# A change to a kernel

A Trainium2 kernel in raw Bass. Each change is traced through the code before it is run; then its result is given, and at the end why.

## The inputs

From the reference program:

~~~python
D_MODEL = 1024
BATCH = 1
SEQ = 128
DEPTH = 2
DEC_BATCH = 1
DEC_SEQ = 512
PAST_LEN = 128
GRID_W = 64
N_EVEN = (DEPTH + 1) // 2
N_ODD = DEPTH // 2
NA_HEADS = 8
NA_HEAD_DIM = 64
NA_ROWS = 8
NA_COLS = 16
MLA_HEADS = 8
MLA_Q_RANK = 384
MLA_KV_RANK = 256
MLA_NOPE_DIM = 64
MLA_ROPE_DIM = 32
MLA_V_DIM = 64
RET_HEADS = 4
RET_DK = D_MODEL // RET_HEADS
RET_DV = 2 * D_MODEL // RET_HEADS
RET_CHUNK = 128
FFN_DIM = ((8 * D_MODEL // 3 + 127) // 128) * 128
N_MOD = 9
Q_BLOCK = 128
ROPE_BASE = 10000.0
EPS = 1e-6
NA_WIDTH = NA_HEADS * NA_HEAD_DIM
MLA_OUT = MLA_HEADS * MLA_V_DIM
EVEN_IN = 3 * NA_WIDTH + MLA_Q_RANK + MLA_KV_RANK + MLA_ROPE_DIM
RET_IN = 2 * RET_HEADS * RET_DK + 3 * RET_HEADS * RET_DV
kernel_name = 'hybrid_diffusion_na_mla_retention_step'
_drawn_inputs = setup_inputs
def setup_inputs(seed: int = 0) -> dict:
    key = jax.random.key(seed)
    ks = iter(jax.random.split(key, 32))
    f32 = jnp.float32
    D = D_MODEL
    def nrm(shape, scale):
        return jax.random.normal(next(ks), shape, f32) * scale
    base_decay = jnp.log(1.0 - 2.0 ** (-5.0 - jnp.arange(RET_HEADS, dtype=f32)))
    return {
        'x_prompt': nrm((BATCH, SEQ, D), 1.0),
        'x_sample': nrm((DEC_BATCH, DEC_SEQ, D), 1.0),
        'c': nrm((DEC_BATCH, D), 1.0),
        'cache_na_k': nrm((DEC_BATCH, N_EVEN, PAST_LEN, NA_HEADS, NA_HEAD_DIM), 1.0),
        'cache_na_v': nrm((DEC_BATCH, N_EVEN, PAST_LEN, NA_HEADS, NA_HEAD_DIM), 1.0),
        'cache_mla_ckv': nrm((DEC_BATCH, N_EVEN, PAST_LEN, MLA_KV_RANK), 1.0),
        'cache_mla_krope': nrm((DEC_BATCH, N_EVEN, PAST_LEN, MLA_ROPE_DIM), 1.0),
        'state_ret': nrm((DEC_BATCH, N_ODD, 2, RET_HEADS, RET_DK, RET_DV), 0.5),
        'c_ctx': nrm((D,), 1.0),
        'norm_g': 1.0 + nrm((DEPTH, 3, D), 0.05),
        'ada_w': nrm((DEPTH, D, N_MOD * D), 0.5 * D ** -0.5),
        'ada_b': nrm((DEPTH, N_MOD * D), 0.02),
        'ffn_w13': nrm((DEPTH, 2, D, 2 * FFN_DIM), D ** -0.5),
        'ffn_w2': nrm((DEPTH, 2, FFN_DIM, D), FFN_DIM ** -0.5),
        'mix_w_in': nrm((N_EVEN, D, EVEN_IN), D ** -0.5),
        'mla_q_norm': 1.0 + nrm((N_EVEN, MLA_Q_RANK), 0.05),
        'mla_kv_norm': 1.0 + nrm((N_EVEN, MLA_KV_RANK), 0.05),
        'mla_w_uq': nrm((N_EVEN, MLA_Q_RANK, MLA_HEADS * (MLA_NOPE_DIM + MLA_ROPE_DIM)), MLA_Q_RANK ** -0.5),
        'mla_w_ukv': nrm((N_EVEN, MLA_KV_RANK, MLA_HEADS * (MLA_NOPE_DIM + MLA_V_DIM)), MLA_KV_RANK ** -0.5),
        'na_rpb': nrm((N_EVEN, NA_HEADS, 2 * NA_ROWS - 1, 2 * NA_COLS - 1), 0.05),
        'mix_w_out': nrm((N_EVEN, NA_WIDTH + MLA_OUT, D), (NA_WIDTH + MLA_OUT) ** -0.5),
        'ret_w_in': nrm((N_ODD, D, RET_IN), D ** -0.5),
        'ret_log_decay': base_decay[None, None, :] * (1.0 + nrm((N_ODD, 2, RET_HEADS), 0.1)),
        'ret_w_out': nrm((N_ODD, RET_HEADS * RET_DV, D), (RET_HEADS * RET_DV) ** -0.5),
        'final_norm_g': 1.0 + nrm((D,), 0.05),
    }
def setup_inputs(seed=0):
    import zlib
    import numpy as np
    out = dict(_drawn_inputs(seed))
    spreads = {}
    factors = {'cache_na_k': 3.336,
     'cache_mla_ckv': 6.46,
     'cache_mla_krope': 8.0,
     'mla_q_norm': 8.0,
     'na_rpb': 64.0}
    for name, (base, spread) in spreads.items():
        noise = np.random.default_rng([zlib.crc32(name.encode()), seed]).standard_normal(out[name].shape)
        drawn = base * np.exp(spread * noise) if base else spread * noise
        out[name] = __import__('jax').numpy.asarray(drawn.astype(out[name].dtype))
    for name, factor in factors.items():
        out[name] = (out[name] * factor).astype(out[name].dtype)
    return out
~~~

## The kernel

This version passes the check below. Parts that the changes do not touch are left out, as marked.

~~~python
import math
from contextlib import ExitStack
import numpy as np
import concourse.bass as bass
from concourse import mybir
D = 1024
P = 128
KD = D // P
NCTX, NLAT, PAST = 128, 512, 128
T = NCTX + NLAT
HT = T // 2
NT = T // P
GRID_W = 64
ROWS = NLAT // GRID_W
# ... lines 15 to 23 left out
RING = 4
LEAD = 2
BW = 1024
F0 = [sum(ROUNDS[:r]) for r in range(len(ROUNDS))]
PER = [BW // (nf * P) for nf in ROUNDS]
RB = [2 * F0[r] + sum(KD // per for per in PER[:r]) for r in range(len(ROUNDS))]
FFN_BLOCKS = 2 * FT + sum(KD // per for per in PER)
CLASSIC = (4, 2, 2, 2)
T_PAIR = (1, 0, 0, 0)
EM_BLOCKS = 31
# ... lines 34 to 40 stand in the diff
ADA_DN = [[6, 6, 6, 2], [6, 6, 6, 1], [6, 6, 4, 0], [0] * 4]
ADA_FFN = [sum(ADA_UP[q]) + ADA_GATE[q] + sum(ADA_DN[q]) for q in range(4)]
ADA_EM = 16
ADA_AT = [0, ADA_FFN[0] + ADA_EM, ADA_FFN[0] + ADA_EM + ADA_FFN[1]]
ADA_RET = ADA_AT[2] + ADA_FFN[2]
FFN_AT = [0, FFN_BLOCKS + EM_BLOCKS, 2 * FFN_BLOCKS + EM_BLOCKS,
          3 * FFN_BLOCKS + EM_BLOCKS + RH * RET_HEAD_BLOCKS]
EM_AT = FFN_BLOCKS
# ... lines 49 to 60 left out
NA_BIAS = {1: 0, 2: 320, 3: 320, 4: 704}
# ... lines 62 to 83 left out
def squared(nn, k, h=0):
# ... lines 85 to 87 left out
def summed(nn, k, h=0):
# ... lines 89 to 108 left out
def weight_slots(q, shift):
    last_use = {}
    for n in range(FFN_AT[q] - RING, FFN_AT[q]):
        for half in range(2):
            last_use[2 * ((n + shift) % RING) + half] = (n, ("block", n))
    slot, after = {}, {}
    at, turn = 2 * ((FFN_AT[q] + shift) % RING), FFN_AT[NFFN] + 1
    def take(key, halves):
        nonlocal at, turn
        used = [(at + i) % (2 * RING) for i in range(halves)]
# ... lines 119 to 134 left out
    return slot, after, (slot[("block", down_block(q, LAST, 0))] // 2 - down_block(q, LAST, 0)) % RING
# ... lines 136 to 160 left out
def build(nc, a):
# ... lines 162 to 164 left out
    with ctx:
# ... lines 166 to 178 left out
        x_cols, x = xs[:, 1:KD + 1, :], xs[:, 0:KD, :]
# ... lines 180 to 186 left out
        raw = place("raw", RING * BW).rearrange("p (r c) -> p r c", r=RING)
        w_at = cursor[0]
        w2s = place("w2s", RING * 2 * BW, at=w_at).rearrange("p (r s c) -> p r s c", r=RING, s=2)
        w2 = place("w2", RING * 2 * BW, f32r).rearrange("p (r s c) -> p r s c", r=RING, s=2)
        ident = place("ident", P)
        ones = place("ones", P)
        rope_mla = place("rope_mla", NLAT)
# ... lines 194 to 199 left out
        colmask = place("colmask", 80, at=base + BW // 2 * 4)
        rope_ret = place("rope_ret", 4 * 72).rearrange("p (a c) -> p a c", a=4)
        mod = place("mod", ADA_VECS * 16).rearrange("p (v m s) -> p v m s", v=ADA_VECS, m=KD)
        adab = place("adab", ADA_VECS * KD).rearrange("p (v m) -> p v m", v=ADA_VECS)
        gcol = place("gcol", 7 * KD).rearrange("p (n m) -> p n m", n=7)
        gq = place("gq", 8)
# ... lines 206 to 212 left out
        mhalf = place("mhalf", 16)
# ... lines 214 to 229 left out
        ada1f = place("ada1", ADA1 * BW, at=h_at).rearrange("p (b c) -> p b c", b=ADA1)
        ada1 = [ada1f[:, b:b + 2, :] for b in range(0, ADA1, 2)]
        assert h_at + ADA1 * BW * 4 <= e_h + 3 * 4 * 2 * HT * 4
# ... lines 233 to 244 left out
        acc = place("acc", 2 * BW, at=crow_at).rearrange("p (s c) -> p s c", s=2)
# ... lines 246 to 304 left out
        ps = ctx.enter_context(nc.psum_tensor("ps", [P, 8, 512], fp32))
# ... lines 306 to 311 left out
        names = {}
        def sem(name):
            names[name] = ctx.enter_context(nc.semaphore(name))
            return names[name]
        wt_load = [sem(f"wt_load{i}") for i in range(RING)]
        wt_hi, wt_lo = sem("wt_hi"), sem("wt_lo")
        wt_free = sem("wt_free")
        cc_ld, const_ld = sem("cc_ld"), sem("const_ld")
# ... lines 320 to 326 stand in the diff
        ada_rowc, crow_ld, crow_done = sem("ada_rowc"), sem("crow_ld"), sem("crow_done")
        silu_done = sem("silu_done")
        up_free = sem("up_free")
        g_hi = sem("g_hi")
        g_lo = sem("g_lo")
        x_upd = sem("x_upd")
        sq_done, sq_add, st_mm = sem("sq_done"), sem("sq_add"), sem("st_mm")
        x_h0, dn_half = sem("x_h0"), sem("dn_half")
# ... lines 335 to 378 left out
        def slot_of(n):
# ... lines 380 to 382 left out
            return (n + SHIFT[sum(down_block(q, LAST, 0) <= n for q in range(NFFN))]) % RING
        def done(n):
            return n + RING + 1
        def raw_of(kind, n):
            return raw[:, PLACE[(kind, n)] % RING, :]
        def loaded(engine, kind, n):
            at = PLACE[(kind, n)]
            engine.wait_ge(wt_load[at % RING], 16 * (at // RING + 1))
# ... lines 391 to 419 left out
            return raw_of("w", n)[:, half * 512:half * 512 + 512]
        def t_part(v, i):
            return e2[:, v, :, i, :]
        def t_value(v):
            return e2s[:, v, :, 1, :]
        def t_first(q):
            return 4 * sum(c < FT for c in CLASSIC[:q])
        def h_value(h, k):
# ... lines 428 to 433 stand in the diff
            return ps[:, (0, 2, 3)[g % 3], :] if g < NU else bank2(g % 2)
        def turned(g):
            return ps[:, 4 + g % 2, :] if g < NU else bank2(2)
        UNITS = [(h, b) for h in range(NAH) for b in (1, 2, 3, 4, 0)]
        NU = len(UNITS)
        STEPS = [(0, 0, False, True), (0, 1, False, True)]
        for c in range(4):
            STEPS += [(1 + c, 0, True, c < 3), (4 - c, 1, True, c < 3)]
        NSTEP = len(STEPS)
        Y_ORDER = sorted(((t, max(i for i, st in enumerate(STEPS) if st[0] == t)) for t in range(NT)),
                         key=lambda y: y[1])
        U_STEPS = [i for i, s in enumerate(STEPS) if s[3]]
# ... lines 446 to 460 stand in the diff
                        sp.wait_ge(wt_hi, m + 1)
                        sp.wait_ge(wt_lo, m + 1)
                    else:
                        sp.wait_ge(ada_op, worked(m))
                if kind == "w":
                    cols = block_cols(n)
                    sp.dma_start(raw[:, i % RING, 0:cols], a["ws"][n][:, 0:cols]).then_inc(wt_load[i % RING], 16)
                else:
                    sp.dma_start(raw[:, i % RING, :], a["ada"][2 * KD + n]).then_inc(wt_load[i % RING], 16)
            for h in range(2):
                for k in range(0, KD, 2):
                    sp.wait_ge(y_rdy, KD * h + k + 2)
                    sp.dma_start(a["yT"][:, k:k + 2, h * HT:(h + 1) * HT], ybuf[k // 2][:, :, h * HT:(h + 1) * HT]
                                 ).then_inc(out_done, 16)
            sp.wait_ge(out_done, 16 * (KD + 6))
            sp.wait_ge(r_sxout, 16 * 2 * RH)
        @block.gpsimd
        def _(pool):
            def add_square(nn, k, h):
# ... lines 480 to 484 left out
                pool.tensor_tensor(acc_sq, acc_sq, new_sq, ALU.add).then_inc(sq_add, 1)
            def half_pow(nn, h):
                pool.wait_ge(n_var, 2 * nn + h + 1)
                pool.tensor_tensor(nrs[0:ST, NS * h:NS * h + NS], nvar[0:ST, NS * h:NS * h + NS], mhalf[0:ST, 0:NS], ALU.pow
                                   ).then_inc(n_pow, 1)
            def norm_pow(nn):
                if nn:
                    for k in range(1, MH[nn]):
                        add_square(nn, k, None)
# ... lines 494 to 500 stand in the diff
                if nn:
                    low = nn < KD - 2
                    pool.wait_ge(n_diag, 2 * nn + 1)
                    for k in range(MH[nn] + 1, KD - 1):
                        add_square(nn, k, 1)
                    if low:
                        low_part(nn, 0, 1)
                    add_square(nn, KD - 1, 1)
# ... lines 509 to 520 left out
            def row_load(to):
                pool.dma_start(to.rearrange("p s c -> p (s c)"), a["crow"].to_broadcast([P, 2 * BW])
                               ).then_inc(crow_ld, 16)
            def condition_load(b):
                pool.wait_ge(ada_op, worked(b - 2))
                pool.dma_start(cond_of(b), a["ada"][2 * KD + b]).then_inc(cond_ld[b % 2], 16)
            def ffn_conditions(q):
                pool.wait_ge(h_hi, chunk(NORM_BEFORE[q], 1, KD - 1))
                ahead = 2 + sum(ADA_UP[q][0:T_PAIR[q]])
                for b in range(ADA_AT[q], ADA_AT[q] + ahead):
                    condition_load(b)
                t_lows(q)
                for b in range(ADA_AT[q] + ahead, ADA_AT[q] + ADA_FFN[q]):
                    condition_load(b)
            def t_lows(q):
# ... lines 536 to 545 stand in the diff
                    low_part(0, h, k)
            ffn_conditions(0)
            pool.wait_ge(wt_free, done(pair_block(0, LAST, ROUNDS[LAST] - 1) + 1))
            row_load(crow_em)
            for b in range(2):
                condition_load(ADA_FFN[0] + b)
            norm_pow(1)
            for b in range(2, ADA_EM):
                condition_load(ADA_FFN[0] + b)
            pool.wait_ge(e_var, 1)
            pool.tensor_tensor(nrs[:, 0:2 * NT], nvar[:, 0:2 * NT], mhalf[:, 0:2 * NT], ALU.pow).then_inc(e_pow, 1)
            pool.wait_ge(h_lo, 16)
            pool.wait_ge(h_odd, 16)
            steps = 0
            pool.wait_ge(ada_op, worked(ADA_FFN[0] + ADA_EM - 1))
            for buf in bias:
                for at, cols in ((NA_BIAS[1], 192), (NA_BIAS[2], 256), (NA_BIAS[4], 192)):
                    pool.memset(buf[:, at + cols:at + cols + PAST], 0.0)
# ... lines 564 to 569 stand in the diff
                        pool.wait_ge(bias_rdy, h)
                    rows_load(h + 1)
                if h >= 2:
                    pool.wait_ge(s_neg, 5 * (h - 2) + 4)
                pool.wait_ge(rows_ld[h % 2], 16 * (h // 2 + 1))
                r3 = rows[:, h % 2, :].rearrange("p (n r) -> p n r", r=ROWS)
                for b, n0, n1, m0 in ((1, 8, 32, 0), (2, 0, 32, 24), (4, 0, 24, 56)):
                    n = n1 - n0
                    dst = bias[h % 2][:, NA_BIAS[b]:NA_BIAS[b] + n * ROWS].rearrange("p (n r) -> p n r", r=ROWS)
                    ins = pool.tensor_tensor(dst, r3[:, n0:n1, :],
                                             colmask[:, m0:m0 + n].rearrange("p (n o) -> p n o", o=1)
                                             .to_broadcast([P, n, ROWS]), ALU.add)
                ins.then_inc(bias_rdy, 1)
            pool.wait_ge(em_kr, 1)
            pool.dma_start(rope_mla[64:128], a["rope_rows"]).then_inc(rope_ld, 16)
# ... lines 585 to 592 left out
            for hd in range(RH):
# ... lines 594 to 597 left out
                for i, (t, s, reads, makes) in enumerate(STEPS):
                    g = NSTEP * hd + i
                    if reads:
                        def q_decay(j, tt, ss):
# ... lines 602 to 608 left out
                            pool.tensor_tensor(rqd[:, j % 4, :, :], rq[:, :, tt * P:(tt + 1) * P],
                                               rtab[:, 2 + ss:3 + ss, :].to_broadcast([P, 2, P]),
# ... lines 611 to 620 left out
                    pool.tensor_tensor(hst[:, g % 2, 2:3], hst[:, g % 2, 0:1], mhalf[:, 0:1], ALU.pow
# ... lines 622 to 641 left out
        def _(act):
# ... lines 643 to 670 left out
            def norm_sq(k, nn, ready, h=None):
                if not nn:
                    act.wait_ge(x_ld[k // 2], 16)
# ... lines 674 to 681 left out
                dst, src = tmp_q[:, sq_slot(k), :], (x_cols if nn < 2 else x)[:, k, :]
                if h is not None:
                    dst, src = half_of(dst, h), half_of(src, h)
                act.activation(dst, src, ACT.Square).then_inc(sq_done, 1)
# ... lines 686 to 688 left out
                if not nn and h and k == 0:
                    split(2)
            def norm_tail(nn, ready, l, s, second=lambda: None, third=lambda: None):
                if nn:
                    second()
                    for k in range(MH[nn], KD - 1):
                        norm_sq(k, nn, ready, 1)
                        if k == 4:
# ... lines 697 to 702 stand in the diff
                                ins = act.activation(h_value(h, k)[:, c0 - h * HT:c1 - h * HT], tmp_u[:, k % 4, c0:c1],
                                                     ACT.Identity, bias=mod[:, NMOD * l + 3 * s, k, st:st + 1])
                            ins.then_inc(h_val, 1)
                            act.wait_ge(h_val, 16 * NORM_BEFORE.index(nn) + 8 * h + k + 1)
                            act.activation(half_of(h2[:, k, 0, :], h), h_value(h, k), ACT.Copy).then_inc(h_hi, 1)
                            after_chunk(nn, h, k, ready)
                            continue
                        odd = k % 2
                        for c0, c1, st in half_parts(h):
                            ins = act.activation(tmp_u[:, k % 4, c0:c1] if odd else h2[:, k, 0, c0:c1],
                                                 tmp_u[:, k % 4, c0:c1], ACT.Identity,
                                                 bias=mod[:, NMOD * l + 3 * s, k, st:st + 1])
# ... lines 715 to 819 left out
            def ffn(q):
# ... lines 821 to 840 left out
                for j in range(4):
                    if j == 2:
                        split(n0 + j + LEAD)
                    if j:
                        for m in (2 * j - 2, 2 * j - 1):
                            norm_sq(m, nn, xb, 0 if m >= MH[nn] else None)
                for m in (6, 7):
                    norm_sq(m, nn, xb, 0)
# ... lines 849 to 859 stand in the diff
                for k in range(MH[0], KD):
                    norm_sq(k, 0, 0, h)
            for j in range(2):
                act.wait_ge(ada_op, 16 * (j + 1))
                act.activation(acc[0:2, j, :], bank2(j)[0:2, :], ACT.Copy).then_inc(ada_rowc, 1)
# ... lines 865 to 871 stand in the diff
            split(n0 + 1 + LEAD, (n0 + 1 + LEAD) % RING)
            act.wait_ge(st_mm, 4)
            act.wait_ge(h_lo, 16)
            act.wait_ge(h_odd, 16)
            act.wait_ge(ada_op, worked(ADA_FFN[0] - 1))
            act.dma_start(ka[:, :, 0:PAST], a["cache_k"]).then_inc(em_ld, 16)
            act.dma_start(ckvr[:, :, 0:PAST], a["cache_ckv"]).then_inc(em_ld2, 16)
            for e in range(13):
                if e > 1:
                    split(n0 + e + LEAD, (n0 + e + LEAD) % RING)
# ... lines 882 to 887 left out
                else:
                    dst = cqr[:, e, :] if e < 3 else ckvr[:, e - 3, PAST:] if e < 5 else ka[:, e - 9, PAST:]
                    act.activation(dst, src, ACT.Copy).then_inc(em_ev, 1)
# ... lines 891 to 900 left out
            for j in range(5):
                split(n0 + 13 + j + LEAD, (n0 + 13 + j + LEAD) % RING)
# ... lines 903 to 905 left out
            act.dma_start(a["new_kr"], rope_mla[32:64, 0:P]).then_inc(out_done, 16)
# ... lines 907 to 982 left out
            for m in range(4):
                split(n0 + 18 + m + LEAD, (n0 + 18 + m + LEAD) % RING)
# ... lines 985 to 989 left out
            split(n0 + 22 + LEAD, (n0 + 22 + LEAD) % RING)
# ... lines 991 to 996 left out
            for p in range(4):
                n = n0 + 23 + p
                split(n + LEAD, (n + LEAD) % RING)
# ... lines 1000 to 1016 left out
            for j in range(4):
                n = n0 + 27 + j
                if j < 3:
                    split(n + LEAD, (n + LEAD) % RING)
# ... lines 1021 to 1025 left out
            norm_tail(2, EM_X + 8, 0, 2, lambda: split(FFN_AT[1] + 1, (FFN_AT[1] + 1) % RING),
                      lambda: split(FFN_AT[1] + LEAD, (FFN_AT[1] + LEAD) % RING))
            ffn(1)
            ffn(2)
            split(RET_AT + 1 + LEAD, (RET_AT + 1 + LEAD) % RING)
# ... lines 1031 to 1035 left out
            act.dma_start(lgd, a["decay"].rearrange("(o c) -> o c", o=1).to_broadcast([P, 8])).then_inc(r_ld, 16)
            def lead(n):
                split(n + LEAD, (n + LEAD) % RING)
# ... lines 1039 to 1104 left out
            norm_tail(5, RET_X + 8 * (RH - 1), 1, 2, lambda: split(FFN_AT[3] + 1, (FFN_AT[3] + 1) % RING),
                      lambda: split(FFN_AT[3] + LEAD, (FFN_AT[3] + LEAD) % RING))
# ... lines 1107 to 1109 left out
        def _(dve):
# ... lines 1111 to 1121 left out
            def ada_blocks(count, rows=crow):
                for b in range(turned_in[0], turned_in[0] + count):
                    j, k = 2 + b // KD, b % KD
                    if k == 0:
                        dve.wait_ge(ada_ev, j)
                    cond_loaded(dve, b)
                    for i, (c0, c1, row, to) in enumerate(((0, BW // 2, 0, 0), (BW // 2, BW, 0, 2), (0, BW, 1, 1))):
                        dve.wait_ge(ada_op, worked(b - 1) + i)
                        at = cond_of(b)[:, c0:c1]
                        dve.tensor_tensor_reduce(at if row else unused[b >= ADA_AT[1]], at, rows[:, row, c0:c1], 1.0, 0.0,
                                                 ALU.mult, ALU.add, acol[:, k, to:to + 1]).then_inc(ada_op, 1)
                    if k == KD - 1:
                        ada_out(j)
                turned_in[0] += count
            turned_in = [0]
            def ada_out(j):
                dve.wait_ge(ada_op, worked(KD * (j - 1) - 1))
# ... lines 1139 to 1150 stand in the diff
                                  nrs[:, first:first + NT].rearrange("p (t o) -> p t o", o=1).to_broadcast([P, NT, P]),
                                  ALU.mult).then_inc(diag_sem, 1)
            def half_var(nn, h):
                dve.wait_ge(st_mm, 2 * nn + h + 1)
                dve.tensor_scalar(nvar[0:ST, NS * h:NS * h + NS], ps[0:ST, 6 + h, 0:NS], 1.0 / D, EPS, ALU.mult, ALU.add
                                  ).then_inc(n_var, 1)
            def half_diag(nn, h):
                dve.wait_ge(n_pow, 2 * nn + h + 1)
                dve.tensor_tensor(hdiag[0:ST], ident[0:ST, 0:ST].rearrange("p (o c) -> p o c", o=1)
                                  .to_broadcast([ST, NS, ST]),
                                  nrs[0:ST, NS * h:NS * h + NS].rearrange("p (t o) -> p t o", o=1)
                                  .to_broadcast([ST, NS, ST]), ALU.mult).then_inc(n_diag, 1)
            def norm_scale(l, s):
                dve.wait_ge(ada_ev, NMOD * l + 3 * s + 2 if l or s else 1)
                link(dve.tensor_scalar(amul, mod[:, NMOD * l + 3 * s + 1], 1.0, None, ALU.add))
                link(dve.tensor_tensor(amul, amul, gcol[:, 3 * l + s, :].rearrange("p (m o) -> p m o", o=1)
                                       .to_broadcast([P, KD, 2]), ALU.mult))
            def half_lines(nn, h, l, s, after):
                xn = x_cols if nn < 2 else x
                dve.wait_ge(n_rb, 2 * nn + h + 1)
                for k in range(KD + 2):
                    if k < KD:
                        if k >= 4 and nn in NORM_BEFORE:
                            dve.wait_ge(h_val, 16 * NORM_BEFORE.index(nn) + 8 * h + k - 3)
                        elif k >= 4:
                            low_done(dve, nn, h, k - 4)
                        for c0, c1, st in half_parts(h):
                            ins = dve.scalar_tensor_tensor(tmp_u[:, k % 4, c0:c1], xn[:, k, c0:c1], amul[:, k, st:st + 1],
                                                           pair(2)[:, c0:c1], ALU.mult, ALU.mult)
                        ins.then_inc(n_u, 1)
                    if k >= 2 and k % 2 == 0:
                        dve.wait_ge(h_hi, chunk(nn, h, k - 2))
                        if nn in NORM_BEFORE:
                            ins = dve.tensor_tensor(half_of(h2[:, k - 2, 1, :], h), h_value(h, k - 2),
                                                    half_of(h2[:, k - 2, 0, :], h).bitcast(fp32), ALU.subtract)
                        for c0, c1, st in half_parts(h) if nn not in NORM_BEFORE else ():
                            ins = dve.scalar_tensor_tensor(h2[:, k - 2, 1, c0:c1], tmp_u[:, (k - 2) % 4, c0:c1],
                                                           mod[:, NMOD * l + 3 * s, k - 2, st:st + 1],
                                                           h2[:, k - 2, 0, c0:c1].bitcast(fp32), ALU.add, ALU.subtract)
                        ins.then_inc(h_lo, 1)
                    if k in after:
                        after[k]()
            def half_out(h, after):
                dve.wait_ge(n_rb, 12 + h + 1)
                for k in range(KD):
                    dve.scalar_tensor_tensor(half_of(ybuf[k // 2][:, k % 2, :], h), half_of(x[:, k, :], h),
                                             gcol[:, 6, k:k + 1], pair_half(2, h), ALU.mult, ALU.mult
# ... lines 1198 to 1200 left out
            def add_half(m, h, pr, g, count):
                xn = x_cols if count <= EM_X else x
                if count > 8:
                    dve.wait_ge(x_upd, count - 8)
                for c0, c1, st in half_parts(h):
                    ins = dve.scalar_tensor_tensor(xn[:, m, c0:c1], pair(pr)[:, c0:c1], g[:, m, st:st + 1],
                                                   xn[:, m, c0:c1], ALU.mult, ALU.add)
# ... lines 1208 to 1219 left out
            def add_to_x(m, pr, g, count):
                xn = x_cols if count <= EM_X else x
                if count > 8:
                    dve.wait_ge(x_upd, count - 8)
                for part, st in ((ctx_of, 0), (lat_of, 1)):
                    ins = dve.scalar_tensor_tensor(part(xn[:, m, :]), part(pair(pr)),
                                                   g[:, m, st:st + 1], part(xn[:, m, :]), ALU.mult, ALU.add)
                ins.then_inc(x_upd, 1)
            def add_by_rows(m, pr, g, count):
                dve.wait_ge(x_upd, count - 1)
                dve.scalar_tensor_tensor(ctx_of(x[:, m, :]), ctx_of(pair(pr)), g[:, m, 0:1], ctx_of(x_cols[:, m, :]),
                                         ALU.mult, ALU.add)
                dve.scalar_tensor_tensor(by_rows(lat_of(x[:, m, :])), by_columns(lat_of(pair(pr))), g[:, m, 1:2],
                                         by_columns(lat_of(x_cols[:, m, :])), ALU.mult, ALU.add).then_inc(x_upd, 1)
            def left_first_sum(q, f, n):
                loaded(dve, "w", n + 1)
                wait_slot(dve, q, product(q, f, 1))
                dve.tensor_tensor(left_value(q, f, 1), quarter(n + 1, 0), quarter(n + 1, 1), ALU.add).then_inc(left_sum, 1)
# ... lines 1238 to 1329 left out
            def second_value(sg, s):
                dve.wait_ge(p_copied, 2 * sg + 1)
                dve.wait_ge(left_free, 5 * sg + 3)
                dve.tensor_tensor(swu[:, s, :], swu[:, s, :], ps[:, 4 * s + 1, 0:HT], ALU.add).then_inc(u2_done, 1)
            def seven_products(q, r, u):
# ... lines 1335 to 1341 left out
                def third_value():
# ... lines 1343 to 1345 left out
                    dve.tensor_tensor(tmp_s[:, s, HT:T], u2, up2, ALU.add).then_inc(c12_done, 1)
                def fourth_value():
                    dve.wait_ge(p_copied, 2 * sg + 2)
                    dve.wait_ge(left_free, 5 * sg + 5)
                    dve.tensor_tensor(v, v, up3, ALU.add).then_inc(v_done, 1)
                first = f == CLASSIC[q]
                def first_half_out(f, n, s):
                    dve.wait_ge(wt_free, done(n + 1))
                    dve.tensor_tensor(tmp_g[:, s, 0:HT], swu[:, s, :], ps[:, 4 * s + 3, 0:HT], ALU.add
# ... lines 1355 to 1399 left out
                dve.tensor_tensor(tmp_g[:, s, HT:T], u2, v, ALU.add).then_inc(c22_done, 1)
# ... lines 1401 to 1415 left out
            def ffn(q, l, s):
                nn, n0, xb = NORM_AFTER[q], down_block(q, LAST, 0), FFN_X[q] + 8 * LAST
                for r, nf in enumerate(ROUNDS):
# ... lines 1419 to 1423 left out
                    if r == 0:
                        ada_blocks(ADA_GATE[q])
                        dve.wait_ge(ada_ev, NMOD * l + 3 * s + 3)
                        link(dve.tensor_scalar(gate, mod[:, NMOD * l + 3 * s + 2], 0.5, None, ALU.mult))
# ... lines 1428 to 1477 left out
                norm_tail(nn, add1, lambda: split(n0 + 3 + LEAD),
                          half_out if q == 3 else lambda h, after: half_lines(nn, h, *NORM_LS[q], after),
# ... lines 1480 to 1482 left out
            def last_projection(nn, n0, out_at, g, xb, l, s):
# ... lines 1484 to 1504 left out
                norm_tail(nn, add1, lambda: split(out_at + 3 + LEAD), lambda h, after: half_lines(nn, h, l, s, after),
                          lambda: split(out_at + 4 + LEAD))
            for c, s in enumerate([wt_free] * RING + [up_free] * 2 + [g_lo] * 2):
                dve.memset(rinv[:, c:c + 1] if c < 4 else rsum[:, c - 4:c - 3], 0.0).then_inc(s, 1)
            for k in range(1, MH[0]):
                dve.wait_ge(sq_done, squared(0, k))
                if k > 1:
                    dve.wait_ge(sq_add, summed(0, k) - 1)
                dve.tensor_tensor(tmp_q[:, 0, :], tmp_q[:, 0, :], tmp_q[:, sq_slot(k), :], ALU.add).then_inc(sq_add, 1)
            for h in range(2):
                for k in range(MH[0], KD):
                    dve.wait_ge(sq_done, squared(0, k, h))
                    dve.wait_ge(sq_add, summed(0, k, h) - 1)
# ... lines 1518 to 1524 stand in the diff
            norm_scale(0, 0)
            half_diag(0, 0)
            split(0)
# ... lines 1528 to 1535 stand in the diff
            split(n0 + 1 + LEAD)
            dve.wait_ge(crow_done, 2)
            ada_blocks(1, crow_em)
            for e in range(1, 12):
                if e > 1:
                    split(n0 + e + LEAD)
                    ada_blocks(2 if e <= KD else 1 if e < 10 else 0, crow_em)
                if e <= NAH:
                    h = e - 1
                    dve.memset(qz[h][64:128] if h % 2 == 0 else qz[h][0:64], 0.0)
            dve.wait_ge(ada_op, worked(ADA_FFN[0] + ADA_EM - 1))
            dve.memset(va_na[6][0:64], 0.0)
            dve.memset(va_na[7][64:128], 0.0).then_inc(pad_done, 1)
            dve.wait_ge(est_mm, 5)
            dve.tensor_scalar(nvar[:, 0:NT], ps[:, 6, 0:NT], 1.0 / QR, EPS, ALU.mult, ALU.add)
            dve.tensor_scalar(nvar[:, NT:2 * NT], ps[:, 6, 8:8 + NT], 1.0 / KVR, EPS, ALU.mult, ALU.add
# ... lines 1552 to 1557 stand in the diff
                                         ALU.mult, ALU.mult).then_inc(c_n, 1)
            rstd_diag(NT, 1, e_var, e_pow, e_diag, NT)
            split(n0 + 13 + LEAD)
            dve.wait_ge(wt_free, done(n0 + 13))
            dve.wait_ge(e_rb, 2)
            for j in range(2):
                dve.scalar_tensor_tensor(ckvr[:, j, PAST:], ckvr[:, j, PAST:], gq[:, 3 + j:4 + j],
                                         pair(3), ALU.mult, ALU.mult).then_inc(c_n, 1)
            pk = pair(EM_PAIR[13])
            dve.tensor_tensor(rope_tmp[0:32], lat_of(pk[96:128]), rope_mla[96:128], ALU.mult)
            link(dve.tensor_tensor(rope_mla[0:32], lat_of(pk[64:96]), rope_mla[64:96], ALU.mult))
            link(dve.tensor_tensor(rope_mla[0:32, :], rope_mla[0:32, :], rope_tmp[0:32, :], ALU.add))
            dve.tensor_copy(rope_mla[32:64, 0:P], ctx_of(pk[64:96])).then_inc(em_kr, 1)
# ... lines 1571 to 1583 left out
            def scores(g, na):
# ... lines 1585 to 1588 left out
                if na and b:
# ... lines 1590 to 1593 left out
                    dve.tensor_tensor_reduce(sbs[g % 3][:, 0:nk], src[:, 0:nk], bias[h % 2][:, at:at + nk], -1.0, -NEG,
                                             ALU.add, ALU.min, nm).then_inc(s_neg, 1)
# ... lines 1596 to 1635 left out
            dve.wait_ge(ada_ev, 6)
            for j in range(4):
                split(n0 + 18 + j + LEAD)
                dve.wait_ge(wt_free, done(n0 + 18 + j))
                for m in (2 * j, 2 * j + 1):
                    add_by_rows(m, (m + 1) % 4, mod[:, 5], EM_X + m + 1)
# ... lines 1642 to 1644 left out
            for h in range(MLH):
                dve.tensor_copy(lat_of(kb[h][64:96, PAST:]), rope_mla[0:32])
                dve.tensor_copy(ctx_of(kb[h][64:96, PAST:]), rope_mla[32:64, 0:P]).then_inc(kb_rope, 1)
            dve.wait_ge(rope_ld, 16)
            for p in range(4):
                split(n0 + 23 + p + LEAD)
                for hh in range(2):
# ... lines 1652 to 1656 left out
                    dve.tensor_tensor(rope_tmp[64:96], lat_of(pq[96:128]), rope_mla[96:128], ALU.mult)
                    link(dve.tensor_tensor(lat_of(qb[64:96, h, :]), lat_of(pq[64:96]), rope_mla[64:96], ALU.mult))
                    dve.tensor_copy(ctx_of(qb[64:96, h, :]), ctx_of(pq[64:96]))
                    dve.tensor_tensor(lat_of(qb[64:96, h, :]), lat_of(qb[64:96, h, :]), rope_tmp[64:96], ALU.add
# ... lines 1661 to 1669 left out
            last_projection(2, n0, n0 + 27, mod[:, 5], EM_X + 8, 0, 2)
# ... lines 1671 to 1676 left out
            def rotate(dst, e, scaled, count, pr):
                tile = e % 2
                tab = rope_ret[:, 2 * scaled:2 * scaled + 2, :]
                if tile == 0:
                    cs = [tab[:, k, 0:8].rearrange("p (r o) -> p r o", o=1).to_broadcast([P, ROWS, GRID_W])
                          for k in range(2)]
                else:
                    cs = [tab[:, k, 8:72].rearrange("p (o c) -> p o c", o=1).to_broadcast([P, ROWS, GRID_W])
                          for k in range(2)]
                src = lat_of(pair(pr)).rearrange("p (r c) -> p r c", c=GRID_W)
                out = lat_of(dst).rearrange("p (r c) -> p r c", c=GRID_W)
# ... lines 1688 to 1690 left out
                dve.tensor_scalar(ctx_of(dst), ctx_of(pair(pr)), DK ** -0.5 if scaled else 1.0, None,
                                  ALU.mult)
                link(dve.tensor_tensor(out, src, cs[0], ALU.mult))
                dve.tensor_tensor(lat_of(dst), lat_of(dst), rtmp, ALU.add
# ... lines 1695 to 1706 left out
            for hd in range(RH):
# ... lines 1708 to 1723 left out
                dve.wait_ge(ada_ev, NMOD + 6 + hd)
                ups = 0
                def add_directions(c):
                    t, step = Y_ORDER[c]
                    dve.wait_ge(r_gt, NSTEP * hd + step + 1)
                    dve.tensor_tensor(rg[:, 0, t, :], rg[:, 0, t, :], rg[:, 1, t, :], ALU.add).then_inc(r_y, 1)
                for i, (t, s, reads, makes) in enumerate(STEPS):
# ... lines 1731 to 1737 left out
                    dve.tensor_scalar(hst[:, g % 2, 0:1], bnmv[:, g % 2, 1:2], EPS, None, ALU.add).then_inc(r_bn, 1)
                    if makes:
# ... lines 1740 to 1745 left out
                        else:
# ... lines 1747 to 1750 left out
                            dve.scalar_tensor_tensor(rst[:, s, :], rst[:, s, :], cdec[:, c:c + 1], uu,
                                                     ALU.mult, ALU.add).then_inc(r_supd, 1)
# ... lines 1753 to 1772 left out
                if hd == RH - 1:
                    last_projection(5, None, H.out, mod[:, NMOD + 5], RET_X + 8 * hd, 1, 2)
                    break
                for j in range(4):
# ... lines 1777 to 1779 left out
                    for m in (2 * j, 2 * j + 1):
                        add_to_x(m, RET_PAIRS[m % 4], mod[:, NMOD + 5], RET_X + 8 * hd + m + 1)
            ffn(3, 1, 2)
        @block.tensor
        def _(pe):
            def have(n, i=None):
                pe.wait_ge(wt_lo, n + 1 if i is None else i * RING + (n + 1))
# ... lines 1787 to 1817 left out
            def square_sum(buf, t_cols, bank, first):
                for t in range(NT):
                    mm = pe.matmul(ps[:, bank, t_cols + t:t_cols + t + 1], tok_tile(buf, t), ones[:, 0:1],
                                   start=first and t == 0, stop=True, skip_group_check=True)
                return mm
            def half_sum(nn, h):
                pe.wait_ge(sq_add, summed(nn, KD - 1, h))
                for i in range(NS):
                    at = h * HT + i * ST
                    mm = pe.matmul(ps[0:ST, 6 + h, i:i + 1], tmp_q[:, 0, at:at + ST], ones[:, 0:1],
                                   start=True, stop=True, skip_group_check=True)
                mm.then_inc(st_mm, 1)
            def half_rb(nn, h):
                pe.wait_ge(n_diag, 2 * nn + h + 1)
                pe.matmul(pair_half(2, h), ones[0:ST, :], hdiag[0:ST].rearrange("p t c -> p (t c)"),
# ... lines 1833 to 1855 left out
            def broadcast_rstd(pr):
                for half in range(2):
                    mm = pe.matmul(pair_half(pr, half), ones,
# ... lines 1859 to 1955 left out
                            half_sum(nn, 0)
                        elif h and m == KD - 2:
                            half_rb(nn, 0)
                if q == 3:
                    half_sum(6, 1)
                    half_rb(6, 1)
            NORM_AFTER = [1, 3, 4, 6]
            pe.wait_ge(sc_done, 1)
# ... lines 1964 to 1983 stand in the diff
                        row_to_columns(0)
                    if j and k == 6:
                        half_rb(0, 0)
            half_rb(0, 1)
            row_to_columns(1)
            ffn(0, 0)
            n0 = EM_AT
            have(n0 + 2)
# ... lines 1992 to 2044 left out
            def weight_mm(g, na):
# ... lines 2046 to 2053 left out
                for kt, c in enumerate(at):
                    mm = pe.transpose(turned(g)[:, kt * P:(kt + 1) * P], src[:, c:c + P], ident)
# ... lines 2056 to 2195 left out
            for hd in range(RH):
# ... lines 2197 to 2203 left out
                def transposed_keys(t):
# ... lines 2205 to 2207 left out
                    for d in range(2):
                        mm = pe.matmul(ps[:, 5 + t % 3, d * P:(d + 1) * P], tok_tile(rk[:, d, :], t),
                                       ident, is_transpose=True, start=True, stop=True)
# ... lines 2211 to 2283 left out
                for c, (t, _) in enumerate(Y_ORDER):
                    pe.wait_ge(r_y, NT * hd + c + 1)
                    for j in range(4):
                        dst = ps[:, 0, j * P:(j + 1) * P] if t == 0 else ps[:, 4 + j, (t - 1) * P:t * P]
                        mm = pe.transpose(dst, rg[:, 0, t, j * P:(j + 1) * P], ident)
# ... lines 2289 to 2368 left out
def shape_constants():
# ... lines 2370 to 2372 left out
    c = {"ident": np.eye(P, dtype=f), "ones": np.ones((P, P), f), "mhalf": np.full((P, 16), -0.5, f)}
# ... lines 2374 to 2381 left out
    c["rope_mla"] = t
# ... lines 2383 to 2391 left out
    c["rope_ret"] = r.reshape(P, -1)
# ... lines 2393 to 2395 left out
    c["colmask"] = np.where(np.concatenate(wins, 1), 0.0, NEG).astype(f)
# ... lines 2397 to 2420 left out
def kernel(**inputs):
# ... lines 2422 to 2428 left out
    arrays["ada"] = np.concatenate([by_row[KD:2 * KD], by_row[:KD], by_column[2 * KD:]])
    arrays["crow"] = np.stack([w["c_ctx"].reshape(-1), w["c"][0].reshape(-1)]).reshape(1, 2 * D)
    arrays["adab"] = columns(w["ada_b"].reshape(-1))
    arrays["gcol"] = np.concatenate([columns(w["norm_g"].reshape(-1)), columns(w["final_norm_g"])], 1)
    gq = np.zeros((P, 8), np.float32)
    gq[:, 0:3] = columns(w["mla_q_norm"][0])
    gq[:, 3:5] = columns(w["mla_kv_norm"][0])
    arrays["gq"] = gq
# ... lines 2437 to 2439 left out
    arrays["xT"] = xt.T.reshape(KD, P, T).transpose(1, 0, 2)
# ... lines 2441 to 2466 left out
~~~

## The check

Each version is built for the chip and then run in the instruction-level simulator with its race detector on. The run must end, and the outputs must be finite and agree with the reference within bounds. A version can fail by a data race, a semaphore race, a deadlock, NaN or inf, wrong values, a read of memory that it has not written, or a refusal by the build. The simulator fills memory that was never written with NaN and refuses most reads of bytes that still belong to an earlier tile. The race detector takes semaphore waits and drains, with what follows from them, as order. Queue order serves between TensorE's matmuls and transposes, except in the row-tile case below; on another engine it does not order a compute instruction's write after an earlier compute instruction's read, whatever the distance. It also counts as data races, when nothing orders them, two engines on one PSUM bank and 32-partition quadrant, reads included; two matmuls from different row tiles of one tiling mode into one bank and quadrant; and two Pool instructions in which different Q7 cores both read or both write the same 16 partitions, the cores being counted from each operand's start partition. A wait on an engine's compute instruction covers its earlier compute instructions. Most reads of SBUF or PSUM bytes last written under another tensor's name are refused, padding included.

## Change 1, to the kernel above

~~~diff
--- before.py
+++ after.py
@@ -34,7 +34,7 @@
 RET_HEAD_BLOCKS = 20
 ADA1 = 2 * KD
 ADA_VECS = 2 * NMOD
-FIRST_BANK = [5, 0]
+FIRST_BANK = [5, 0, 7]
 ADA_UP = [[2, 1, 2, 0, 0, 1, 0, 1, 0, 1, 0, 2, 0, 1, 0, 1, 0, 1, 0, 1, 0, 0],
           [0, 0, 0, 0, 1, 1, 0, 1, 0, 1, 0, 0, 0, 1, 0, 1, 0, 0, 0, 1, 0, 0], [0] * FT, [0] * FT]
 ADA_GATE = [2, 2, 0, 0]
@@ -320,7 +320,8 @@
         x_ld = [sem(f"x_ld{i}") for i in range(KD // 2)]
         sc_done = sem("sc_done")
         ada_op, ada_mm, ada_ev = sem("ada_op"), sem("ada_mm"), sem("ada_ev")
-        ada1_load = [sem(f"ada1_load{i}") for i in range(ADA1 // 2)]
+        ada1_load = [sem(f"ada1_load{i}") for i in range(ADA1 // 2 + 1)]
+        late_ld, shift_half = sem("late_ld"), sem("shift_half")
         cond_ld = [sem(f"cond_ld{i}") for i in range(2)]
         oe_hi, oe_lo = sem("oe_hi"), sem("oe_lo")
         rope_ld = sem("rope_ld")
@@ -428,6 +429,8 @@
             if h == 0:
                 return e2s[:, 2, k, 1, :] if k < 4 else tscr[:, k - 4, :]
             return e2s[:, k // 4, k % 4, 1, :]
+        def first_landed(b):
+            return ada1_load[b if b < 2 else b // 2 + 1]
         def keys_of(b, na):
             return P if b == 0 else NA_WINDOW[b][1] + PAST if na else T
         def score_bank(g):
@@ -446,15 +449,22 @@
         @block.sync
         def _(sp):
             sp.dma_start(cc, a["cc"]).then_inc(cc_ld, 16)
-            for k in range(0, KD, 2):
-                sp.dma_start(x_cols[:, k:k + 2, :], a["xT"][:, k:k + 2, :]).then_inc(x_ld[k // 2], 16)
-            for dst, name in ((ident, "ident"), (ones, "ones"), (rope_mla, "rope_mla"), (colmask, "colmask"),
-                              (rope_ret.rearrange("p a c -> p (a c)"), "rope_ret"),
-                              (adab.rearrange("p v m -> p (v m)"), "adab"),
-                              (gcol.rearrange("p n m -> p (n m)"), "gcol"), (gq, "gq"), (mhalf, "mhalf")):
+            for b in range(2):
+                sp.dma_start(ada1f[:, b, :], a["ada"][b]).then_inc(first_landed(b), 16)
+            def first_pair(b):
+                sp.dma_start(ada1[b // 2], a["ada"][b:b + 2].rearrange("b p c -> p b c")).then_inc(first_landed(b), 16)
+            for b in (4, 6):
+                first_pair(b)
+            for dst, name in ((ident, "ident"), (ones, "ones"), (adab.rearrange("p v m -> p (v m)"), "adab"),
+                              (gcol.rearrange("p n m -> p (n m)"), "gcol"), (mhalf, "mhalf")):
                 sp.dma_start(dst, a[name]).then_inc(const_ld, 16)
-            sp.wait_ge(ada1_load[4], 16)
+            for b in (8, 10, 14):
+                first_pair(b)
             for i, (kind, n) in enumerate(ORDER):
+                if i == RING:
+                    for dst, name in ((rope_mla, "rope_mla"), (colmask, "colmask"),
+                                      (rope_ret.rearrange("p a c -> p (a c)"), "rope_ret"), (gq, "gq")):
+                        sp.dma_start(dst, a[name]).then_inc(late_ld, 16)
                 if i >= RING:
                     before, m = ORDER[i - RING]
                     if before == "w":
@@ -494,7 +504,7 @@
                     for k in range(MH[nn], KD):
                         add_square(nn, k, 0)
                 else:
-                    pool.wait_ge(const_ld, 144)
+                    pool.wait_ge(const_ld, 80)
                 if nn:
                     add_square(nn, MH[nn], 1)
                 half_pow(nn, 0)
@@ -536,10 +546,10 @@
                 for v in range(3):
                     pool.wait_ge(t_neg, 3 * q + v + 1)
                     pool.dma_start(t_part(v, 1), tsum[v], accum_op=ALU.add).then_inc(t_sub[v], 16)
-            for b in range(2):
-                pool.dma_start(ada1[b], a["ada"][2 * b:2 * b + 2].rearrange("b p c -> p b c")).then_inc(ada1_load[b], 16)
+            pool.wait_ge(x_ld[2], 16)
+            pool.dma_start(ada1[6], a["ada"][12:14].rearrange("b p c -> p b c")).then_inc(first_landed(12), 16)
             norm_pow(0)
-            pool.wait_ge(ada_mm, 2)
+            pool.wait_ge(ada_mm, 3)
             row_load(crow)
             for h in range(2):
                 for k in (1, 3, 5, 7):
@@ -564,6 +574,7 @@
             def rows_load(h):
                 pool.dma_start(rows[:, h % 2, :], a["rpb"][h]).then_inc(rows_ld[h % 2], 16)
             rows_load(0)
+            pool.wait_ge(late_ld, 64)
             for h in range(NAH):
                 if h + 1 < NAH:
                     if h >= 1:
@@ -697,6 +708,8 @@
                             third()
                 for h in range(2):
                     for k in range(KD if l is not None else 0):
+                        if not nn and not h and k == KD // 2:
+                            act.wait_ge(ada_ev, 2)
                         act.wait_ge(n_u, chunk(nn, h, k))
                         if nn in NORM_BEFORE:
                             for c0, c1, st in half_parts(h):
@@ -849,11 +862,11 @@
                 norm_tail(nn, xb, *NORM_LS[q], lambda: split(n0 + 3 + LEAD), lambda: split(n0 + 4 + LEAD))
             NORM_LS = [(0, 1), (1, 0), (1, 1), (None, None)]
             NORM_AFTER = [1, 3, 4, 6]
+            act.dma_start(ada1[1], a["ada"][2:4].rearrange("b p c -> p b c")).then_inc(first_landed(2), 16)
             act.wait_ge(cc_ld, 16)
             act.activation(sc.rearrange("p k s -> p (k s)"), cc, ACT.Silu).then_inc(sc_done, 1)
-            for b in range(4, ADA1, 2):
-                act.dma_start(ada1[b // 2], a["ada"][b:b + 2].rearrange("b p c -> p b c")
-                              ).then_inc(ada1_load[b // 2], 16)
+            for k in range(0, KD, 2):
+                act.dma_start(x_cols[:, k:k + 2, :], a["xT"][:, k:k + 2, :]).then_inc(x_ld[k // 2], 16)
             for k in range(MH[0]):
                 norm_sq(k, 0, 0)
             for h in range(2):
@@ -865,7 +878,7 @@
                 if j == 0:
                     split(0, 0)
                     split(1, 1)
-            act.wait_ge(ada_ev, 2)
+            act.wait_ge(shift_half, 1)
             norm_tail(0, 0, 0, 0)
             ffn(0)
             n0 = EM_AT
@@ -1139,12 +1152,13 @@
                 dst, b = mod[:, j, :, :], adab[:, j, :].rearrange("p (m o) -> p m o", o=1)
                 link(dve.tensor_tensor(dst, acol[:, :, 0:2], b.to_broadcast([P, KD, 2]), ALU.add))
                 dve.tensor_tensor(dst[:, :, 0:1], dst[:, :, 0:1], acol[:, :, 2:3], ALU.add).then_inc(ada_ev, 1)
-            def first_out(j):
-                dve.wait_ge(ada_mm, j + 1)
-                v = 1 - j
-                dve.tensor_tensor(mod[:, v, :, :], ps[:, FIRST_BANK[j], 0:16].rearrange("p (m s) -> p m s", s=2),
-                                  adab[:, v, :].rearrange("p (m o) -> p m o", o=1).to_broadcast([P, KD, 2]), ALU.add
-                                  ).then_inc(ada_ev, 1)
+            def first_out(j, m0=0, m1=KD):
+                dve.wait_ge(ada_mm, 1 if j == 0 else 2 if m1 < KD else 3)
+                v, n = 1 - j, m1 - m0
+                dve.tensor_tensor(mod[:, v, m0:m1, :],
+                                  ps[:, FIRST_BANK[j + (m0 > 0)], 2 * m0:2 * m1].rearrange("p (m s) -> p m s", s=2),
+                                  adab[:, v, m0:m1].rearrange("p (m o) -> p m o", o=1).to_broadcast([P, n, 2]), ALU.add
+                                  ).then_inc(ada_ev if m1 == KD else shift_half, 1)
             def rstd_diag(count, nn_done, var_sem, pow_sem, diag_sem, first):
                 dve.wait_ge(pow_sem, nn_done)
                 dve.tensor_tensor(diag, ident.rearrange("p (o c) -> p o c", o=1).to_broadcast([P, NT, P]),
@@ -1518,7 +1532,7 @@
                     dve.tensor_tensor(half_of(tmp_q[:, 0, :], h), half_of(tmp_q[:, 0, :], h),
                                       half_of(tmp_q[:, sq_slot(k), :], h), ALU.add).then_inc(sq_add, 1)
             dve.wait_ge(sc_done, 1)
-            dve.wait_ge(const_ld, 144)
+            dve.wait_ge(const_ld, 80)
             for h in range(2):
                 half_var(0, h)
             first_out(0)
@@ -1528,8 +1542,8 @@
             split(1)
             def shift_out():
                 half_diag(0, 1)
-                first_out(1)
-            half_lines(0, 0, 0, 0, {1: shift_out})
+                first_out(1, 0, KD // 2)
+            half_lines(0, 0, 0, 0, {1: shift_out, 3: lambda: first_out(1, KD // 2, KD)})
             half_lines(0, 1, 0, 0, {3: lambda: split(2)})
             ffn(0, 0, 0)
             n0 = EM_AT
@@ -1552,6 +1566,7 @@
                               ).then_inc(e_var, 1)
             rstd_diag(NT, 1, e_var, e_pow, e_diag, 0)
             split(n0 + 12 + LEAD)
+            dve.wait_ge(late_ld, 64)
             dve.wait_ge(e_rb, 1)
             for j in range(3):
                 dve.scalar_tensor_tensor(cqr[:, j, :], cqr[:, j, :], gq[:, j:j + 1], pair(3),
@@ -1964,20 +1979,21 @@
             def row_to_columns(j):
                 pe.wait_ge(ada_rowc, j + 1)
                 for m in range(KD):
-                    mm = pe.matmul(ps[:, FIRST_BANK[j], 2 * m:2 * m + 2], acc[0:2, j, m * P:(m + 1) * P],
-                                   ident[0:2, 0:2], start=True, stop=True)
-                mm.then_inc(ada_mm, 1)
+                    mm = pe.matmul(ps[:, FIRST_BANK[j + (j and m >= KD // 2)], 2 * m:2 * m + 2],
+                                   acc[0:2, j, m * P:(m + 1) * P], ident[0:2, 0:2], start=True, stop=True)
+                    if m == KD - 1 or j and m == KD // 2 - 1:
+                        mm.then_inc(ada_mm, 1)
             for j in range(2):
                 for k in range(KD):
                     b = KD * j + k
-                    pe.wait_ge(ada1_load[b // 2], 16)
+                    pe.wait_ge(first_landed(b), 16)
                     src = ada1[b // 2][:, b % 2, :]
                     for c in range(2):
                         mm = pe.matmul(ps[0:2, 2 * j + c, :], sc[:, k, :], src[:, c * 512:(c + 1) * 512],
                                        start=(k == 0), stop=(k == KD - 1))
                     mm.then_inc(ada_op, 2)
                     if j and k == 2:
-                        pe.wait_ge(const_ld, 144)
+                        pe.wait_ge(const_ld, 80)
                         for h in range(2):
                             half_sum(0, h)
                     if j and k == 3:
~~~

### Trace

1. Hunks in order.
   - `FIRST_BANK` gains bank 7.
   - `ada1_load` grows to 9 semaphores; `late_ld` and `shift_half` are new.
   - `first_landed(b)` maps block to semaphore.
   - Sync: loads `ada1f` blocks 0, 1 and pairs 4, 6, 8, 10, 14, then five constants on `const_ld`. Four constants move to `late_ld` at `i == RING`, and the wait on `ada1_load[4]` goes.
   - Pool: `const_ld` wait 80, `ada1[6]` after `x_ld[2]`, `ada_mm` wait 3 before `row_load(crow)`, `late_ld` wait before the bias loop.
   - ACT: `ada_ev` 2 is awaited at k=4 of half 0, it loads `ada1[1]` and `x_cols`, and it waits `shift_half` before `norm_tail`.
   - DVE: `first_out` takes an m range, `const_ld` is 80, the shift comes out in two parts, `late_ld` precedes `gq`.
   - PE: `row_to_columns(1)` uses banks 0 and 7 and increments `ada_mm` twice; the load and constant waits change.

2. Do all 16 blocks land, each under the semaphore PE awaits? `b if b < 2 else b // 2 + 1` gives 0→0, 1→1, 2 and 3→2, 4 and 5→3, 6→4, 8→5, 10→6, 12→7, 14 and 15→8. The list has 16//2+1 = 9 entries. Issuers: Sync for 0, 1, 4, 6, 8, 10, 14; ACT for 2; Pool for 12. Each semaphore gets one DMA of 16 and each wait is 16, so no mixed count can satisfy a wait. PE reads `ada1[b // 2][:, b % 2, :]`, a view of the same `ada1f`. All covered.

3. Constants: `ident`, `ones`, `adab`, `gcol`, `mhalf` make 5 × 16 = 80, the full total. PE uses `ident` first in `row_to_columns(0)` at j=1, k=3, after its wait at k=2. DVE waits before `first_out(0)` and `norm_scale`; Pool waits before `half_pow`. The printed code has no remaining wait of 144. Whether an omitted line has one cannot be told.

4. Late constants: four DMAs, 64. `gq` is read by DVE after `late_ld` 64, and the later `rope_mla` and `rope_ret` reads by DVE follow the same wait. Pool reads `colmask` after its own wait, and its overwrite of `rope_mla[64:128]` comes later still. ACT's `new_kr` DMA reads `rope_mla[32:64, 0:P]`, which DVE writes before `em_kr`; the ACT wait line is omitted. Could Sync stall before issuing them? At i=4 they precede the wait on ORDER[0], so nothing blocks them. `colmask` shares a region at `base`, but its old load stood at the start and had to survive until the bias loop, so no earlier writer needs its bytes. Closed.

5. What did `sp.wait_ge(ada1_load[4], 16)` guard? It stood before weight DMAs into `raw`, which is placed at its own cursor, while `ada1` lies at `h_at`. The first RING blocks have fresh destinations, and later blocks keep waits on `wt_hi`, `wt_lo` or `ada_op`. The removed wait only paced traffic.

6. `x_cols` loads move to ACT. Their readers are `norm_sq`, waiting `x_ld[k // 2]`, and DVE, which follows the chain from squares to `n_rb`. Pool's `x_ld[2]` wait needs only ACT, which first needs `cc_ld` from Sync's first DMA. The Pool DMA for block 12 is needed at j=1, k=4. The half sums at k=2 need the squares and DVE's sums, neither of which needs block 12. No cycle there.

7. `row_to_columns` by hand. For j=0, `j and ...` is 0, so bank 5 takes all m, with one increment at m=7: `ada_mm`=1. For j=1, m=0..3 go to FIRST_BANK[1]=0, columns 0..7, `ada_mm`=2 at m=3; m=4..7 go to FIRST_BANK[2]=7, columns 8..15, `ada_mm`=3. `first_out(0)` waits 1 and reads bank 5. `first_out(1, 0, 4)` waits 2, reads bank 0 columns 0:8. `first_out(1, 4, 8)` waits 3, reads bank 7 columns 8:16. Shapes are [P,4,2] on all operands, with one PSUM input, fp32. Pool's `row_load(crow)` over `acc` waits 3, hence after every PE read of `acc`.

8. Bank 7 also holds `half_sum(0, 1)` in `ps[0:ST, 7, 0:NS]`, read by `half_var(0, 1)`. Does PE write bank 7 while DVE reads it? `row_to_columns(1)` follows `half_rb(0, 1)`, which waits `n_diag` 2 from `half_diag(0, 1)`, later on DVE than `half_var(0, 1)`. A wait on that instruction covers the earlier read. Each `start=True` clears written bits of the bank, not data, as the Trainium skill's PSUM page states, and nothing accumulates there. Bank 0 previously held row j=0; ACT's copy is covered by `ada_rowc` 2. During DVE's read of bank 0, PE writes bank 7, a different bank.

9. Does DVE or ACT deadlock around the split shift? DVE: lines k=0 and 1, then `half_diag(0, 1)`, then `ada_mm` 2, then `shift_half`=1. PE reaches this after `n_diag` 2. DVE k=2 waits `h_hi` for chunk 0; ACT has passed `shift_half` and produces it. After k=3 DVE waits `ada_mm` 3, needing only PE's next four matmuls, then raises `ada_ev` to 2. ACT at k=4 waits that value. DVE k=4 waits `h_val` 1, already made. For k=7, `h_val` 4 comes from ACT k=3, before its new wait. No cycle.

10. Are mod bytes ordered? ACT reads `mod[:, 0, k, :]` for k=0..3 after `shift_half`, while DVE writes m=4..7, disjoint bytes. ACT k=4..7 and half 1 follow `ada_ev` 2. NORM_BEFORE[0] is norm 0 by its use in `ffn_conditions(0)`, so DVE's low part uses `h_value` and does not read the shift. `ada_ev` still totals two from `first_out`, so later thresholds hold.

11. Bank reuse by `ffn(0)` on PE. A bank 0 write needs h2 data, thus `h_hi`, thus `shift_half`, thus the bank 0 read done. Bank 7 is weaker: its DVE read ends only before chunk 4's `h_hi`. A first product streaming chunks 0..3 into bank 7 would race. The PE bank choice is in omitted lines. Only blocks 0 and 1 are split by ACT before half 1 (`split(2)` at h=1, k=0), one gate and up pair, four banks; pair 2 (banks 4, 5) holds the broadcast. Banks 0 to 3 are consistent with this, but not shown.

12. ACT writes into regions overlapping `ada1` still follow PE's last `ada1` read, through `ada_mm` 2. DVE's start at `n_rb` 1 is unchanged.

13. Every printed count and order holds. The riskiest access is DVE's read of bank 7 in `first_out(1, KD // 2, KD)`; `ada_mm` 3 orders it after the write, and ACT's `ada_ev` 2 at k=4 stands before later chunks. The residual risk is the omitted PE bank order. The forecast is a pass.

Verdict before the run: it passes the check (chance of passing: 86 in 100).

### Result

The version passed the check. It also gave the right result on a Trainium2 chip.

## Why change 1 passed

A near version failed with a data race:

~~~text
PsumBankConflict: PSUM bank conflict (core 0): DVE READ(ps) and the earlier PE WRITE(ps) both use PSUM bank 0, partitions 0-31, and nothing orders them: the earlier instruction is PE instruction #58 and engine DVE is only synchronized with PE instructions through #54.
Prior Instruction I-15779 :  PE Matmult out=[dt.float32@ps_set+14:[[4096, 128], [1, 2]]] in=[dt.float32@ident_56_set:[[128, 2], [1, 2]], dt.float32@acc_102_set+1920:[[2048, 2], [1, 128]]] start_tensor_calc=True stop_tensor_calc=True tile_size=(32, 128) tile_position=(0, 0)  update:S[ada_mm]++1
[cut]
~~~

From that version to this one:

~~~diff
--- before.py
+++ after.py
@@ -35,5 +35,5 @@
 ADA1 = 2 * KD
 ADA_VECS = 2 * NMOD
-FIRST_BANK = [5, 0]
+FIRST_BANK = [5, 0, 7]
 ADA_UP = [[2, 1, 2, 0, 0, 1, 0, 1, 0, 1, 0, 2, 0, 1, 0, 1, 0, 1, 0, 1, 0, 0],
           [0, 0, 0, 0, 1, 1, 0, 1, 0, 1, 0, 0, 0, 1, 0, 1, 0, 0, 0, 1, 0, 0], [0] * FT, [0] * FT]
@@ -1157,5 +1157,5 @@
                 v, n = 1 - j, m1 - m0
                 dve.tensor_tensor(mod[:, v, m0:m1, :],
-                                  ps[:, FIRST_BANK[j], 2 * m0:2 * m1].rearrange("p (m s) -> p m s", s=2),
+                                  ps[:, FIRST_BANK[j + (m0 > 0)], 2 * m0:2 * m1].rearrange("p (m s) -> p m s", s=2),
                                   adab[:, v, m0:m1].rearrange("p (m o) -> p m o", o=1).to_broadcast([P, n, 2]), ALU.add
                                   ).then_inc(ada_ev if m1 == KD else shift_half, 1)
@@ -1980,6 +1980,6 @@
                 pe.wait_ge(ada_rowc, j + 1)
                 for m in range(KD):
-                    mm = pe.matmul(ps[:, FIRST_BANK[j], 2 * m:2 * m + 2], acc[0:2, j, m * P:(m + 1) * P],
-                                   ident[0:2, 0:2], start=True, stop=True)
+                    mm = pe.matmul(ps[:, FIRST_BANK[j + (j and m >= KD // 2)], 2 * m:2 * m + 2],
+                                   acc[0:2, j, m * P:(m + 1) * P], ident[0:2, 0:2], start=True, stop=True)
                     if m == KD - 1 or j and m == KD // 2 - 1:
                         mm.then_inc(ada_mm, 1)
~~~

The place most open to failure is the split shift. `first_out(1, 0, KD // 2)` waits `ada_mm` 2 and reads PSUM while PE may still run the `row_to_columns(1)` matmuls for m=4..7. Here those four go to bank 7, through `FIRST_BANK[j + (j and m >= KD // 2)]`, and DVE's first read touches bank 0 alone. The second read takes bank 7 through `FIRST_BANK[j + (m0 > 0)]` after `ada_mm` 3.

The near version kept all eight matmuls in `FIRST_BANK[j]`, bank 0. Its message names a DVE read and the earlier PE write #58, with DVE synchronized only through #54. The difference of four is the second half, m=4..7. The printed output `ps_set+14`, one `[1, 2]` run, and the input offset `acc_102_set+1920` (1024 + 7*128) identify m=7, so the unordered read is the first-half one. Its columns 0..7 are disjoint from column 14, but the bank is shared.

The deciding rule is that two engines may not be on one PSUM bank and 32-partition quadrant unordered, whatever the columns. The check, the message and the Trainium skill's PSUM page all state it. In the kernel before the change, a single increment after m=7 and `dve.wait_ge(ada_mm, j + 1)` ordered the whole row before the read.

The trace in hindsight. Step 7 traces the banks and counts and step 8 closes the read: "During DVE's read of bank 0, PE writes bank 7, a different bank", which answers the exact hazard of the near version. Step 13 names the bank 7 read as riskiest; the near version shows the bank 0 read was the one the new bank protects, though that read was covered in step 8. Step 1 misstates one order: Sync issues the five constants after pair 6 and before pairs 8, 10 and 14, not after all the pairs. Nothing later in the trace rests on that order. Steps 3, 4 and 11 rested on left-out lines: a possible remaining wait of 144, ACT's wait before the `new_kr` DMA, and PE's bank order in `ffn(0)`. The pass settles all three for the check; the chip run gave the right result too.

To carry over. When a PSUM result is handed over in parts so that a reader may start before the writer ends, check that the parts still being written lie in another bank or quadrant than the part read; disjoint columns do not suffice.
